# A change to a kernel

A Trainium2 kernel in raw Bass. Each change is traced through the code before it is run; then its result is given, and at the end why.

## The inputs

From the reference program:

~~~python
D_MODEL = 1024
BATCH = 1
SEQ = 256
DEPTH = 2
DEC_BATCH = 1
DEC_SEQ = 512
PAST_LEN = 128
A_HEADS = 4
A_QK_DIM = 64
A_V_DIM = 2 * A_QK_DIM
B_HEADS = 4
B_K_DIM = 64
B_V_DIM = 128
B_GATE_RANK = 16
B_GATE_NORM = 16.0
B_CHUNK = 64
C_HEADS = 4
C_QK_DIM = 128
C_V_DIM = 256
C_CHUNK = 64
C_FGATE_BIAS_LO = 3.0
C_FGATE_BIAS_HI = 6.0
D_FF = 256 * (-(-8 * D_MODEL // (3 * 256)))
Q_BLOCK = 128
EPS = 1e-6
N_EVEN = (DEPTH + 1) // 2
N_ODD = DEPTH // 2
EVEN_IN_SIZES = (A_HEADS * 2 * A_QK_DIM, A_HEADS * 2 * A_QK_DIM, A_HEADS * A_V_DIM,
                 B_HEADS * B_K_DIM, B_HEADS * B_K_DIM, B_HEADS * B_V_DIM, B_HEADS * B_V_DIM, 2 * B_GATE_RANK)
EVEN_IN = sum(EVEN_IN_SIZES)
EVEN_MIX = A_HEADS * A_V_DIM + B_HEADS * B_V_DIM
ODD_IN_SIZES = (C_HEADS * C_QK_DIM, C_HEADS * C_QK_DIM, C_HEADS * C_V_DIM, C_HEADS * C_V_DIM, 4 * C_HEADS)
ODD_IN = sum(ODD_IN_SIZES)
ODD_MIX = C_HEADS * C_V_DIM
kernel_name = 'hybrid_diffattn_gla_mlstm_encoder'
~~~

The reference program's inputs, by name, type and shape:

~~~text
x_prompt: float32 [1, 256, 1024]
x_sample: float32 [1, 512, 1024]
c_prompt: float32 [1, 1024]
c_sample: float32 [1, 1024]
w_mod: float32 [2, 1024, 6144]
b_mod: float32 [2, 6144]
norm1_g: float32 [2, 1024]
norm2_g: float32 [2, 1024]
even_w_in: float32 [1, 1024, 3104]
even_lam_q1: float32 [1, 64]
even_lam_k1: float32 [1, 64]
even_lam_q2: float32 [1, 64]
even_lam_k2: float32 [1, 64]
even_attn_sub_g: float32 [1, 128]
even_gk_w_f: float32 [1, 16, 256]
even_gk_b_f: float32 [1, 256]
even_gk_w_b: float32 [1, 16, 256]
even_gk_b_b: float32 [1, 256]
even_gla_norm_g: float32 [1, 512]
even_w_out: float32 [1, 1024, 1024]
odd_w_in: float32 [1, 1024, 3088]
odd_gate_b: float32 [1, 16]
odd_norm_g: float32 [1, 1024]
odd_w_out: float32 [1, 1024, 1024]
ffn_w_gu: float32 [2, 1024, 5632]
ffn_w_down: float32 [2, 2816, 1024]
final_g: float32 [1024]
~~~

## The kernel

This version passes the check below. Parts that the changes do not touch are left out, as marked.

~~~python
from contextlib import ExitStack, contextmanager
import concourse.bass as bass
from concourse import mybir
F32 = mybir.dt.float32
F32R = mybir.dt.float32r
I32 = mybir.dt.int32
I8 = mybir.dt.int8
BF16 = mybir.dt.bfloat16
ACT = mybir.ActivationFunctionType
ALU = mybir.AluOpType
AX = mybir.AxisListType
P = 128
D = 1024
KD = D // P
DEPTH = 2
SEQS = ((0, 256), (256, 512))
T = 768
TILES = T // P
SEQ_TILES = ((0, 2), (2, 4))
SEQ_OF_TILE = (0, 0, 1, 1, 1, 1)
EPS = 1e-6
FF = 2816
FT = FF // P
FG_TILES = (8, 8, 6)
FG = len(FG_TILES)
FG_FIRST = (0, 8, 16)
UNIT = 256
SLOT = KD * P
SLOTS = 4
A_HEADS, A_QK, A_V = 4, 64, 128
B_HEADS, B_K, B_V, B_RANK, B_NORM, CHUNK = 4, 64, 128, 16, 16.0, 64
C_HEADS, C_QK, C_V = 4, 128, 256
NCH = T // CHUNK
SLOPES = tuple(2.0 ** (-8.0 * (h + 1) / A_HEADS) for h in range(A_HEADS))
LAM_INIT = 0.2
MODT = 6 * KD
Y_PAIRS = (2, 3, 1, 0)
MOD_FIRST = 2 * D
MOD_BLOCK = 512
MOD_KS = 2
MOD_PARTS = KD // MOD_KS
SH1, SC1, G1, SH2, SC2, G2 = (i * KD for i in range(6))
FLOAT_MAX = 3.4028234663852886e38
NARROW_E, NARROW_O = 2 * B_RANK, 4 * C_HEADS
BAND = 896
ODD_TOKENS = (("cv", 0), ("cv", 1), ("co", 0), ("cv", 2), ("cv", 3), ("co", 1), ("co", 2), ("co", 3))
DZ = 896
class Unit:
# ... lines 49 to 62 stand in the diff
        if l % 2 == 0:
            for name, count, kind, ks in (("bqk", 4, "feature", KD), ("lowrank", 1, "narrow", KD), ("bv", 2, "token", KD),
                                          ("aq", 4, "feature", KD), ("ak", 4, "feature", KD), ("bg", 2, "token", KD),
                                          ("av", 2, "token", KD), ("outb", KD, "feature", KD // 2), ("outa", KD, "feature", KD // 2)):
                add(f"{name}{l}", range(count), kind, ks)
        else:
            for name, count, kind in (("cq", 4, "feature"), ("gates", 1, "narrow"), ("ck", 4, "feature")):
                add(f"{name}{l}", range(count), kind)
            for name, head in ODD_TOKENS:
                add(f"{name}{l}", (head,), "token")
            add(f"out{l}", range(KD), "feature")
        for g in range(FG):
            add(f"gu{l}{g}", range(2 * FG_TILES[g]), "feature")
            add(f"down{l}{g}", range(KD), "feature", FG_TILES[g])
    return units
def build(nc, w, outs):
    units = plan_units()
    phase = {}
    for u in units:
        phase.setdefault(u.name, []).append(u)
    ctx = ExitStack()
    with ctx:
        cursor = [(nc.sbuf_base + 31) // 32 * 32]
        def at(name, offset, shape, dt=F32):
            return nc.alloc_sbuf_tensor_at(name, shape, dt, offset=offset)
        def region(nbytes):
            start = cursor[0]
            cursor[0] = start + (nbytes + 31) // 32 * 32
            assert cursor[0] <= nc.sbuf_usable_end, cursor[0]
            return start
        def own(name, shape, dt=F32):
            n = {F32: 4, F32R: 4, I32: 4, I8: 1, BF16: 2}[dt]
            for d in shape[1:]:
                n *= d
            return at(name, region(n), shape, dt)
        ROW = T * 4
        KB = 1024
        X = region(KD * ROW)
        x = at("x", X, [P, KD, T])
        x_kept = nc.dram_tensor("x_kept", (P, KD * T), F32, kind="Internal").ap()
        R = region(SLOTS * SLOT * 4)
        W = region(SLOTS * SLOT * 4)
        raw = at("raw", R, [P, SLOTS * SLOT])
        w_lo = at("w_lo", R, [P, SLOTS * SLOT], F32R)
        w_hi = at("w_hi", W, [P, SLOTS * SLOT], F32R)
# ... lines 108 to 110 left out
        Z = region(90 * KB)
# ... lines 112 to 116 left out
        x_rows = at("x_rows", Z + 24 * KB, [P, TILES, D])
        square = [at(f"square{b}", Z + (2 * GT + b) * ROW, [P, T]) for b in range(2)]
        square_sum = at("square_sum", Z + (2 * GT + 2) * ROW, [P, T])
        rstd_diag = at("rstd_diag", Z + 57 * KB, [P, TILES, P])
        normed = [at(f"normed{b}", Z + 76 * KB + b * ROW, [P, T]) for b in range(2)]
        y_rows = at("y_rows", Z + 24 * KB, [P, TILES, D])
        y = at("y", H, [P, KD, T])
        early_raw = [at(f"early_raw{b}", Z + (12 + 4 * b) * KB, [P, MOD_KS, MOD_BLOCK]) for b in range(2)]
        early_acc = [at(f"early_acc{b}", Z + (8, 20)[b] * KB, [P, 2, MOD_BLOCK]) for b in range(2)]
        late_raw = [at(f"late_raw{b}", Z + (60 + 4 * b) * KB, [P, MOD_KS, MOD_BLOCK]) for b in range(2)]
        late_acc = [at(f"late_acc{b}", Z + (68 + 4 * b) * KB, [P, 2, MOD_BLOCK]) for b in range(2)]
        turned_acc = at("turned_acc", Z + 86 * KB, [P, 2 * MOD_BLOCK])
# ... lines 129 to 161 left out
        z_av = at("z_av", Z + 24 * KB, [P, 2, TILES, UNIT])
        z_b = at("z_b", X, [P, 4, T])
        z_bv = at("z_bv", Z + 48 * KB, [P, 2, TILES, UNIT])
        z_bg = at("z_bg", Z + 36 * KB, [P, 2, TILES, UNIT])
        low = at("low", F, [2 * B_RANK, T])
        q_e = [at(f"q_e{c}", Z + 60 * KB + c * ROW, [P, T]) for c in range(4)]
        k_e = [at(f"k_e{c}", Z + 72 * KB + c * ROW, [P, T]) for c in range(4)]
        kd_tok = [at(f"kd_tok{c}", Z + 36 * KB + c * ROW, [P, TILES, P]) for c in range(4)]
        kd = [at(f"kd{c}", Z + 36 * KB + c * ROW, [P, T]) for c in range(4)]
        gt1 = at("gt1", Z + 24 * KB, [P, T])
        gt2 = at("gt2", Z + 24 * KB + ROW, [P, T])
        gt3 = at("gt3", Z + 24 * KB + 2 * ROW, [P, T])
        restart = [at(f"restart{d}", Z + 24 * KB + 3 * ROW + d * T * 2, [P, T], BF16) for d in range(2)]
        states = at("states", X, [P, 4, NCH, B_V])
        att_sum = [at(f"att_sum{b}", Z + 24 * KB + b * 512, [P, P]) for b in range(2)]
        att = [[at(f"att{b}{d}", Z + 25 * KB + (2 * b + d) * 512, [P, P]) for d in range(2)] for b in range(2)]
        junk_e = at("junk_e", Z + 27 * KB, [P, P])
        decay = own("decay", [P, 4, NCH])
        def o_b(t, h):
            return q_e[2 * (h % 2) + h // 2][:, t * P:(t + 1) * P]
        def o_a(t, h):
            return z_a[:, h, t * P:(t + 1) * P]
        turned_hi = [at(f"turned_hi{h}", Z + (A_HEADS + h) * ROW, [P, T], F32R) for h in range(A_HEADS)]
        turned_lo = [at(f"turned_lo{h}", Z + h * ROW, [P, T], F32R) for h in range(A_HEADS)]
        turned_hi += [at(f"turned_hi{4 + h}", Z + 48 * KB + h * ROW, [P, T], F32R) for h in range(B_HEADS)]
        turned_lo += [at(f"turned_lo{4 + h}", Z + 60 * KB + (2 * (h % 2) + h // 2) * ROW, [P, T], F32R) for h in range(B_HEADS)]
        SPARE = Z + 84 * KB
        band = at("band", SPARE, [P, BAND])
        band_i = at("band_i", Z + 72 * KB, [P, BAND], I32)
        neg_max = at("neg_max", SPARE + 4 * BAND, [P, 24, 2])
        denom = at("denom", SPARE + 4 * BAND + 192, [P, 24, 2])
        recip = at("recip", SPARE + 4 * BAND + 384, [P, 24, 2])
        junk = at("junk", SPARE + 4 * BAND + 576, [P, 256])
        biased = [[at(f"biased{b}{c}", Z + (72 + 2 * (2 * b + c)) * KB, [P, 512]) for c in range(2)] for b in range(2)]
        diff = [at(f"diff{b}", Z + (80 + 2 * b) * KB, [P, 512]) for b in range(2)]
        probs = [[at(f"probs{b}{c}", Z + (36 + 2 * (2 * b + c)) * KB, [P, 512]) for c in range(2)] for b in range(2)]
        diff_t = [at(f"diff_t{b}", Z + (44 + 2 * b) * KB, [P, 4, P]) for b in range(2)]
        z_o = at("z_o", Z, [P, 2 * C_HEADS, T])
        h_o = at("h_o", Z, [P, C_HEADS, TILES, C_V])
        z_cv = at("z_cv", Z + 24 * KB, [P, C_HEADS, TILES, C_V + 1])
        odd_hi = at("odd_hi", Z + 24 * KB, [P, KD, T], F32R)
        odd_lo = at("odd_lo", Z, [P, KD, T], F32R)
        QKB = (4 * 512 + 2 * 256) * 4
        qk = [[at(f"qk{b}_{i}", X + b * QKB + (i * 1024 if i < 2 else 2048 + (i - 2) * 2048),
                  [P, 256 if i < 2 else 512]) for i in range(TILES)] for b in range(2)]
        tri_cols = [256, 128, 512, 384, 256, 128]
        TRI = sum(tri_cols)
        def tri_len(d, i):
            first, n = SEQ_TILES[SEQ_OF_TILE[i]]
            return (first + n - i) * P if d == 0 else (i - first + 1) * P
        def tri_off(d, i):
            return sum(tri_len(d, k) for k in range(i))
        O = Z + 24 * KB + 24 * (C_V + 1) * 4
        weights = [at(f"weights{d}", O + d * TRI * 4, [P, TRI]) for d in range(2)]
        diag = [at("diag0", X + 2 * QKB, [P, DZ]), at("diag1", O + 2 * TRI * 4, [P, DZ])]
        small = O + 2 * TRI * 4 + DZ * 4
        norm2 = at("norm2", small, [P, 2])
        rnorm2 = at("rnorm2", small + 32, [P, 2])
        junk_o = at("junk_o", small + 64, [P, C_V])
        z_co = at("z_co", small + 64 + 4 * C_V, [P, C_HEADS, TILES, C_V])
# ... lines 222 to 227 stand in the diff
        def seq(ap, s):
# ... lines 229 to 235 stand in the diff
        fold_ready = sem("fold_ready")
        sums_ready = sem("sums_ready")
        hi_ready = sem("hi_ready")
        unit_split = sem("unit_split")
        mod_full = sem("mod_full")
        mod_ready = sem("mod_ready")
        group_full = sem("group_full")
        free_act = sem("free_act")
        free_dve = sem("free_dve")
        c_loaded = sem("c_loaded")
        consts_loaded = sem("consts_loaded")
        late_loaded = sem("late_loaded")
        x_loaded = sem("x_loaded")
        pool_made = sem("pool_made")
        cols_full = sem("cols_full")
        cols_done = sem("cols_done")
        c_ready = sem("c_ready")
        dve_step = sem("dve_step")
        acc_step = [sem(f"acc_step{s}") for s in range(2)]
        act_step = sem("act_step")
        sq_ready = sem("sq_ready")
        sq_summed = sem("sq_summed")
        mean_full = sem("mean_full")
        mean_ready = sem("mean_ready")
        root_ready = sem("root_ready")
        rdiag_ready = sem("rdiag_ready")
        rstd_full = sem("rstd_full")
        normed_ready = sem("normed_ready")
        h_hi_ready = sem("h_hi_ready")
        h_ready = sem("h_ready")
        silu_ready = sem("silu_ready")
        act_hi_ready = sem("act_hi_ready")
        act_ready = sem("act_ready")
        tr_full = sem("tr_full")
        tr_free = sem("tr_free")
        y_scaled = sem("y_scaled")
        root_inverse = sem("root_inverse")
        y_ready = sem("y_ready")
        stored = sem("stored")
        lam_loaded = sem("lam_loaded")
        lam_dot = sem("lam_dot")
        lam_exp = sem("lam_exp")
# ... lines 278 to 321 left out
        fb_full = sem("fb_full")
        diag_zero = sem("diag_zero")
        rows_zero = sem("rows_zero")
        diag_ready = sem("diag_ready")
        decay_used = sem("decay_used")
        w_ready = sem("w_ready")
        pv_full = sem("pv_full")
        den_ready = sem("den_ready")
        ho_first = sem("ho_first")
        ho_ready = sem("ho_ready")
        ho_squared = sem("ho_squared")
        groups_of = {"feature": 1, "narrow": 1, "token": TILES}
        g = 0
        for u in units:
            u.g0 = g
            g += groups_of[u.kind]
            u.g1 = g
        groups_before = {name: us[0].g0 for name, us in phase.items()}
        taken = {"act": 0, "dve": 0, "silu": 0}
        bank_user = {}
        tokens = 0
        features = 0
        for u in units:
            base = u.name.rstrip("0123456789")
            if base in ("out", "outa", "outb", "down", "gates"):
                by = "dve"
            elif base == "gu":
                by = ("silu", "dve")[u.n % 2]
            else:
                by = "act"
            pairs = 3 if base in ("gu", "down") else 2
            u.pair = (0 if u.n == 0 and pairs == 3 else features) % pairs
            features = u.pair + 1
            u.banks = [(tokens + m) % 4 for m in range(TILES)]
            if u.kind == "token":
                tokens += TILES
            u.free, u.before = [], []
            for m in range(groups_of[u.kind]):
                keys = (u.banks[m],) if u.kind == "token" else (2 * u.pair, 2 * u.pair + 1)
                u.before.append(sorted({bank_user[key] for key in keys if key in bank_user}))
                taken[by] += 1
                u.free.append((by, taken[by]))
# ... lines 364 to 373 stand in the diff
            u.loaded = loads[u.raw]
        hidden_before = {(l, k): l * FT + FG_FIRST[k] for l in range(DEPTH) for k in range(FG)}
        BEFORE_ODD, ALL_NORMED = 2 * KD, KD
        h_before = {(l, i): KD * (2 * l + i) for l in range(DEPTH) for i in range(2)}
        T_ATT = {t: SEQS[SEQ_OF_TILE[t]][1] for t in range(TILES)}
        ATT_ITERS = [(t, h) for h in range(A_HEADS) for t in range(TILES)]
        COMBOS = [(d, p) for d in range(2) for p in range(2)]
        def seq_chunks(s):
            first, n = SEQS[s][0] // CHUNK, SEQS[s][1] // CHUNK
            return first, n
        STATE_GROUPS = []
        for step in range(SEQS[1][1] // CHUNK - 1):
            for d in range(2):
                group = []
                for p in range(2):
                    for s in range(2):
                        first, n = seq_chunks(s)
                        if step < n - 1:
                            of = first + step if d == 0 else first + n - 1 - step
                            group.append((2 * d + p, of, of + 1 if d == 0 else of - 1, step == 0))
                STATE_GROUPS.append(group)
        states_before = [sum(len(g) for g in STATE_GROUPS[:k]) for k in range(len(STATE_GROUPS) + 1)]
        step_of = {(c, to): i for i, (c, of, to, _) in enumerate(x for g in STATE_GROUPS for x in g)}
        B_ITERS = [(t, 2 * p + m) for p in range(2) for t in range(TILES) for m in range(2)]
        LATE = 16 * 6
# ... lines 399 to 409 stand in the diff
            return r[:, 0:n], hi[:, 0:n], lo[:, 0:n]
        splittable = {}
        for u in units:
            splittable.setdefault(-1 if u.prior is None else u.prior, []).append(u)
        def mean_bank(n):
            return bank[6 if 0 < n < 4 else 0]
        def mod_column(l, c):
            return bank[7][:, (l * MODT + c) * 2:(l * MODT + c) * 2 + 2]
        MOD_BLOCKS = [(l, c) for l in range(DEPTH) for c in range(MOD_FIRST if l == 0 else 0, 6 * D, MOD_BLOCK)]
        MOD_ORDER = [(b, part) for b in range(len(MOD_BLOCKS)) for part in range(MOD_PARTS)]
        first_blocks = [b for b, (l, c) in enumerate(MOD_BLOCKS) if l == 0]
        wide = [at(f"wide{k}", H + k * 8192 if k < 3 else (W, W + 8192, Z, Z + 8192, Z + 16384)[k - 3], [P, MOD_FIRST])
                for k in range(KD)]
        def slots_of(u):
            return 2 * TILES if u.kind == "token" else 2
        mods_at, sums_at, done_at = {}, {}, {}
        EARLY = 6 * MOD_PARTS
        spread = []
        for name, n, count in (("bqk0", 0, 2), ("bqk0", 1, 3), ("bqk0", 2, 2), ("bqk0", 3, 3), ("lowrank0", 0, 2),
                               ("bv0", 0, 4), ("bv0", 1, 4), ("aq0", 0, 2), ("aq0", 1, 2)):
            u = phase[name][n]
            spread += [(u.i, (2 * k + 1) * slots_of(u) // (2 * count)) for k in range(count)]
        assert len(spread) == EARLY
        more = [u.i for l, g in ((0, 0), (0, 1)) for u in phase[f"gu{l}{g}"] + phase[f"down{l}{g}"]][1:]
        n1 = len(MOD_ORDER) - EARLY
        spread += [(more[k * (len(more) - 4) // n1], 0) for k in range(n1)]
        for m, (i, slot) in enumerate(spread):
            mods_at.setdefault((i, slot), []).append(m)
            b, part = MOD_ORDER[m]
            if part == MOD_PARTS - 1:
                sums_at.setdefault(i + 1, []).append(b)
                done_at.setdefault(i + 2, []).append(b)
        assert all(len(b) == 1 for b in sums_at.values())
        def mod_raw(m):
            return (early_raw if m < EARLY else late_raw)[m % 2]
        N_EARLY = EARLY // MOD_PARTS
        def fold_bank(b):
            return bank[7][:, 256 + b % 2 * 32:256 + (b % 2 + 1) * 32]
        def mod_acc(b):
            return (early_acc if b * MOD_PARTS < EARLY else late_acc)[b % 2]
        ATT_PLAN = []
        for j in range(30):
            ATT_PLAN.append(("round", j))
# ... lines 453 to 456 left out
        def place(name, n, slots):
            u = phase[name][n]
            for slot in slots:
                steps_at[u.i, slot] = steps_at.get((u.i, slot), 0) + 1
        for n in range(2):
            place("bv0", n, (2, 5, 8, 11))
        for n, slots in enumerate(((0, 1), (1,), (0, 1), (0,))):
            place("aq0", n, slots)
# ... lines 465 to 504 left out
        def _(sp):
            sp.dma_start(c_rows[0:8, :], w["c_prompt"].rearrange("l (c p) -> (l c) p", p=P)).then_inc(c_loaded, 16)
            sp.dma_start(c_rows[8:16, :], w["c_sample"].rearrange("l (c p) -> (l c) p", p=P)).then_inc(c_loaded, 16)
            def load(u, parts):
                if u.prior is not None:
                    sp.wait_ge(group_full, units[u.prior].g1)
                for dst, src in parts:
                    sp.dma_start(dst, src).then_inc(raw_loaded[u.raw], 16)
            def columns(name, src, first, width=None, only=None):
                for u in phase[name] if only is None else (only,):
                    c = width or u.slots * P
                    half = u.ks // 2
                    dst = slot_of(raw, u)[:, 0:u.ks * c].rearrange("p (k c) -> p k c", k=u.ks)
                    load(u, [(dst[:, k:k + half, :], src[:, k:k + half, first + u.n * c:first + (u.n + 1) * c])
                             for k in (0, half)])
            def gu(l, g):
                src = rows(w["ffn_w_gu"][l])
                for u in phase[f"gu{l}{g}"]:
                    c = u.n % 2 * FF + (FG_FIRST[g] + u.n // 2) * P
                    dst = slot_of(raw, u).rearrange("p (k c) -> p k c", k=KD)
                    load(u, [(dst[:, k:k + KD // 2, :], src[:, k:k + KD // 2, c:c + P]) for k in (0, KD // 2)])
            def down(l, g):
                ks = FG_TILES[g]
                src = rows(w["ffn_w_down"][l, FG_FIRST[g] * P:(FG_FIRST[g] + ks) * P, :])
                for u in phase[f"down{l}{g}"]:
                    dst = slot_of(raw, u)[:, 0:ks * P].rearrange("p (k c) -> p k c", k=ks)
# ... lines 531 to 535 left out
            for l in range(DEPTH):
                if l % 2 == 0:
                    src = rows(w["even_w_in"][l // 2])
                    columns(f"bqk{l}", src, 1536)
                    columns(f"lowrank{l}", src, 3072, NARROW_E)
# ... lines 541 to 547 left out
                else:
                    src = rows(w["odd_w_in"][l // 2])
                    columns(f"cq{l}", src, 0)
                    columns(f"gates{l}", src, 3072, NARROW_O)
# ... lines 552 to 565 left out
        def _(pool):
# ... lines 567 to 589 left out
                                    ).then_inc(fold_ready, 1)
            for g in range(1, 4):
                pool.wait_ge(fold_ready, g + 1)
                nc.gpsimd.affine_select(out=fold[:].rearrange("p (a b) -> p a b", b=32), in_=fold[:].rearrange("p (a b) -> p a b", b=32),
                                        compare_op=ALU.not_equal, fill=1.0, base=-32 * g, pattern=[[0, 4], [-1, 32]], channel_multiplier=1
                                        ).then_inc(fold_ready, 1)
            tri = [junk[:, 0:P], junk[:, P:2 * P]]
            nc.gpsimd.memset(junk[:], 0.0).then_inc(pool_made, 1)
            pool.wait_ge(pool_made, 5)
            for d in range(2):
                for c in range(2):
                    q = slice(c * CHUNK, (c + 1) * CHUNK)
                    nc.gpsimd.memset(tri[d][q, q], 1.0).then_inc(pool_made, 1)
            pool.wait_ge(pool_made, 9)
            nc.gpsimd.affine_select(out=tri[0], in_=tri[0], compare_op=ALU.is_ge, fill=0.0, base=0,
                                    pattern=[[1, P]], channel_multiplier=-1).then_inc(pool_made, 1)
            nc.gpsimd.affine_select(out=tri[1], in_=tri[1], compare_op=ALU.is_ge, fill=0.0, base=0,
                                    pattern=[[-1, P]], channel_multiplier=1).then_inc(pool_made, 1)
            pool.wait_ge(pool_made, 11)
            nc.gpsimd.tensor_copy(mask_fwd[:], tri[0]).then_inc(pool_made, 1)
            nc.gpsimd.tensor_copy(mask_bwd[:], tri[1]).then_inc(pool_made, 1)
            nc.gpsimd.iota(band_i[:], pattern=[[-1, BAND]], base=384, channel_multiplier=1).then_inc(pool_made, 1)
            for a in range(4):
                pool.dma_start(gate_b[32 * a:32 * a + C_HEADS, :], w["odd_gate_b"][0, a * C_HEADS:(a + 1) * C_HEADS].unsqueeze(1)
                              ).then_inc(late_loaded, 16)
            pool.dma_start(gk_w[0:B_RANK, 0, :], w["even_gk_w_f"][0]).then_inc(late_loaded, 16)
            pool.dma_start(gk_w[B_RANK:2 * B_RANK, 1, :], w["even_gk_w_b"][0]).then_inc(late_loaded, 16)
            def mod_loads(first, stop):
                for m in range(first, stop):
                    b, part = MOD_ORDER[m]
                    l, c = MOD_BLOCKS[b]
                    if m >= 2:
                        for s in range(2):
                            pool.wait_ge(acc_step[s], MOD_KS * (m - 1))
                    src = rows(w["w_mod"][l])[:, part * MOD_KS:(part + 1) * MOD_KS, c:c + MOD_BLOCK]
                    pool.dma_start(mod_raw(m)[:], src).then_inc(mod_loaded[m % 2], 16)
            pool.wait_ge(mod_full, KD)
            mod_loads(0, EARLY)
            pool.wait_ge(ob_full, len(B_ITERS))
            pool.dma_start(x[:].rearrange("p k t -> p (k t)"), x_kept).then_inc(x_back, 16)
            pool.wait_ge(group_full, groups_before["gu00"])
            mod_loads(EARLY, len(MOD_ORDER))
# ... lines 632 to 637 stand in the diff
            for b in range(2):
                nc.gpsimd.memset(diag[b][:], 0.0).then_inc(diag_zero, 1)
            pool.wait_ge(w_ready, TILES * len(STEPS))
            pool.dma_start(x[:].rearrange("p k t -> p (k t)"), x_kept).then_inc(x_back, 16)
        @block.tensor
        def _(pe):
            mm = nc.tensor.matmul
            transpose = nc.tensor.transpose
            free = {"act": free_act, "dve": free_dve, "silu": silu_ready}
            def wait_free(u, m=0):
                for by, count in u.before[m]:
                    pe.wait_ge(free[by], count)
            def modulate_first(k):
                pe.wait_ge(wide_loaded[k], 16)
                for c in range(4):
                    last = mm(bank[4 + c][0:2, :], c_cols[:, k, :], wide[k][:, c * 512:(c + 1) * 512], start=(k == 0), stop=(k == KD - 1))
                last.then_inc(mod_full, 1)
            def turn_rows():
                pe.wait_ge(row_taken, 4)
                for c in range(2 * KD):
                    last = transpose(mod_column(0, c), mod_row[:, c * P:(c + 1) * P], ident[0:2, 0:2])
                last.then_inc(mod_full, 1)
            def sum_mods(b):
                l, c0 = MOD_BLOCKS[b]
                for s in range(2):
                    pe.wait_ge(acc_step[s], KD * (b + 1))
                pe.wait_ge(mod_ready, b + 1)
                if b >= N_EARLY:
                    pe.wait_ge(fold_ready, 5)
                    pe.wait_ge(sums_ready, b - N_EARLY + 1)
                    mm(fold_bank(b), fold[:], block_sums[:, b % 2, :, :].rearrange("p s c -> p (s c)"), start=True, stop=True
                       ).then_inc(mod_full, 1)
                    return
                for m in range(MOD_BLOCK // P):
                    for s in range(2):
                        last = mm(mod_column(l, c0 // P + m)[:, s:s + 1], mod_acc(b)[:, s, m * P:(m + 1) * P], ones[:, 0:1],
                                  start=True, stop=True)
                last.then_inc(mod_full, 1)
            def norm_sums(n):
                pe.wait_ge(sq_summed, (KD - 2) * (n + 1))
                for t in range(TILES):
                    mm(mean_bank(n)[:, t:t + 1], square_sum[:, t * P:(t + 1) * P], ones[:, 0:1], start=True, stop=True)
# ... lines 680 to 703 left out
            def mix_steps(u, slot, mix):
                if mix is not None:
                    for _ in range(steps_at.get((u.i, slot), 0)):
                        next(mix)
            def feature_tile(u, operand, before=None, mix=None):
                pe.wait_ge(unit_split, u.i + 1)
                wait_free(u)
                for k in range(u.ks):
                    if before:
                        before(k)
                    wk = [slot_of(wt, u)[:, k * P:(k + 1) * P] for wt in (w_hi, w_lo)]
# ... lines 715 to 722 left out
            def two_feature_tiles(us, operand, before, mix=None):
# ... lines 724 to 726 left out
                for k in range(us[0].ks):
                    before(k)
                    for u in us:
                        wk = [slot_of(wt, u)[:, k * P:(k + 1) * P] for wt in (w_hi, w_lo)]
# ... lines 731 to 737 left out
            def after(u):
                for b in sums_at.get(u.i, ()):
# ... lines 740 to 757 left out
            def token_units(us, mix):
                for u in us:
                    pe.wait_ge(unit_split, u.i + 1)
                    for t in range(TILES):
                        wait_free(u, t)
                        for k in range(KD):
                            last = split_product(bank[u.banks[t]][:, 0:UNIT], k, KD,
                                                 [h[:, k, t * P:(t + 1) * P] for h in (h_hi, h_lo)],
                                                 [slot_of(wt, u)[:, k * UNIT:(k + 1) * UNIT] for wt in (w_hi, w_lo)])
# ... lines 767 to 771 left out
            def narrow_unit(name, width):
# ... lines 773 to 775 left out
                for k in range(KD):
                    wk = [slot_of(wt, u)[:, k * width:(k + 1) * width] for wt in (w_hi, w_lo)]
# ... lines 778 to 789 left out
            def mix_even():
# ... lines 791 to 802 left out
                for by, count in phase["lowrank0"][0].free:
# ... lines 804 to 913 left out
                for kind, j in ATT_PLAN:
                    if kind == "turn":
# ... lines 916 to 927 left out
            def mix_odd():
# ... lines 929 to 961 left out
                for step in ODD_PLAN:
                    if step == "columns":
                        pe.wait_ge(rows_exp, 3)
                        for kind, src in enumerate((i_row, m_row)):
                            for t in range(TILES):
                                c = (kind * TILES + t) * GR
                                last = transpose(bank[6][:, c:c + GR], src[:, t * P:(t + 1) * P], ident[0:GR, 0:GR])
                        last.then_inc(ocols_full, 1)
                    elif step[0] == "first":
                        if step[1] == 0:
                            pe.wait_ge(ocols_ready, 1)
                            for by, count in phase["ck1"][-1].free + phase["cq1"][-1].free:
# ... lines 974 to 1020 left out
            narrow_unit("lowrank0", NARROW_E)
# ... lines 1022 to 1026 left out
            feature_units("outb0", operand=turned(4), mix=mix)
            feature_units("outa0", lambda k: pe.wait_ge(mix_lo, B_HEADS + k + 1), turned(0), mix)
            norm_sums(1)
            for g in range(FG):
                feature_units(f"gu0{g}", after_norm(1) if g == 0 else None)
                down_units(0, g)
            norm_sums(2)
            mix = mix_odd()
            feature_units("cq1", after_norm(2))
            narrow_unit("gates1", P)
            feature_units("ck1", mix=mix)
            token_units(odd_units, mix)
            feature_units("out1", lambda k: pe.wait_ge(mix_lo, KD + k + 1), turned_odd, mix)
            norm_sums(3)
            for g in range(FG):
                feature_units(f"gu1{g}", after_norm(3) if g == 0 else None)
                down_units(1, g)
            norm_sums(4)
            for t in range(TILES):
                if t == 3:
                    pe.wait_ge(mean_ready, 5)
                if t >= 4:
                    pe.wait_ge(y_ready, t - 3)
                for f in range(KD):
                    if t == 0:
                        pe.wait_ge(y_scaled, f + 1)
                    last = transpose(bank[2 * Y_PAIRS[t % 4] + f // 4][:, (f % 4) * P:(f % 4 + 1) * P],
                                     y[:, f, t * P:(t + 1) * P], ident[:])
                last.then_inc(tr_full, 1)
        @block.scalar
        def _(act):
            fn = nc.scalar.activation
            steps = [0]
            def link(ins):
                steps[0] += 1
                ins.then_inc(act_step, 1)
                act.wait_ge(act_step, steps[0])
            splits = [0]
            def split_to(i):
                while splits[0] < len(units):
                    u = units[splits[0]]
                    if u.prior is not None and u.prior > i:
# ... lines 1069 to 1074 stand in the diff
                if mix is not None:
                    for _ in range(steps_at.get((u.i, slot), 0)):
                        next(mix)
            def run(us, take, mix=None):
                for u in us:
                    split_to(u.i - 2)
                    if u.kind == "token":
                        for t in range(TILES):
                            mix_steps(u, 2 * t, mix)
                            take(u, t)
                            if t == 2:
                                split_to(u.i - 1)
                            mix_steps(u, 2 * t + 1, mix)
                    else:
                        extra = max((slot for i, slot in steps_at if i == u.i), default=0) > 1
                        for slot in range(KD if extra else 1):
                            mix_steps(u, slot, mix)
                        take(u)
                        if not extra:
                            mix_steps(u, 1, mix)
            def take_features(dest, scale):
                def take(u):
                    act.wait_ge(group_full, u.g1)
                    for s in range(2):
                        last = fn(seq(dest(u.n), s), pair(u.pair)[s], ACT.Copy, scale=scale(u.n))
                    last.then_inc(free_act, 1)
                return take
            def take_tokens(dest, f=ACT.Copy):
                def take(u, t):
                    act.wait_ge(group_full, u.g0 + t + 1)
                    fn(dest(u.n, t), bank[u.banks[t]][:, 0:UNIT], f).then_inc(free_act, 1)
                return take
            def take_low(u):
                act.wait_ge(group_full, u.g1)
                for s in range(2):
                    last = fn(seq(low, s), pair(u.pair)[s][0:NARROW_E, :], ACT.Copy)
                last.then_inc(free_act, 1)
            def take_nothing(u):
                pass
            def square_tile(n, f):
                if f >= 3:
                    act.wait_ge(sq_summed, (KD - 2) * n + f - 2)
                fn(square_sum[:] if f == 0 else square[f % 2][:], x[:, f, :], ACT.Square).then_inc(sq_ready, 1)
# ... lines 1118 to 1124 left out
            def norm(n, i):
                act.wait_ge(mean_ready, n + 1)
                fn(mean_sq[:], mean_sq[:], ACT.Sqrt).then_inc(root_ready, 1)
                if i is None:
# ... lines 1129 to 1158 left out
            def mix_even():
# ... lines 1160 to 1234 left out
                for kind, j in ATT_PLAN:
                    if kind == "turn":
# ... lines 1237 to 1248 left out
            def mix_odd():
# ... lines 1250 to 1273 left out
                for step in ODD_PLAN:
                    if step == "gates":
                        act.wait_ge(free_dve, phase["gates1"][0].free[0][1])
# ... lines 1277 to 1349 left out
            run(phase["lowrank0"], take_low)
# ... lines 1351 to 1364 left out
            run(phase["cq1"], take_features(lambda n: z_o[:, 2 * n, :], lambda n: 1.0))
            run(phase["gates1"], take_nothing)
# ... lines 1367 to 1381 left out
        def _(dve):
# ... lines 1383 to 1389 left out
            def split_to(i):
                while splits[0] < len(units):
                    u = units[splits[0]]
                    if u.prior is not None and u.prior > i:
# ... lines 1394 to 1446 left out
            def run(us, take=None, mix=None):
                for u in us:
                    split_to(u.i - 2)
                    for b in done_at.get(u.i, ()):
# ... lines 1451 to 1454 left out
                    for slot in range(n):
                        for m in mods_at.get((u.i, slot), ()):
# ... lines 1457 to 1461 left out
                        if mix is not None:
                            for _ in range(steps_at.get((u.i, slot), 0)):
                                next(mix)
                        if u.kind == "token" and slot == 5:
# ... lines 1466 to 1519 left out
            def residual(gate, l, n=None):
                def take(u):
                    f = u.n
                    if n is not None and f >= 2:
# ... lines 1524 to 1551 left out
            def mix_even():
# ... lines 1553 to 1640 left out
                    if it >= 2:
                        dve.wait_ge(probs_ready, 2 * (it - 1))
                    for c in range(2):
                        v.tensor_tensor_reduce(biased[it % 2][c][:, 0:n], bank[4 + c][:, 0:n], band[:, u:u + n],
                                               -SLOPES[h], FLOAT_MAX, ALU.add, ALU.min,
                                               neg_max[:, it, c:c + 1]).then_inc(biased_ready, 1)
                def differences(it):
                    t, h = ATT_ITERS[it]
                    n = T_ATT[t]
                    p0, p1 = (probs[it % 2][c][:, 0:n] for c in range(2))
                    dve.wait_ge(probs_ready, 2 * it + 2)
                    link(v.reciprocal(recip[:, it, :], denom[:, it, :]))
                    link(v.tensor_scalar(recip[:, it, 1:2], recip[:, it, 1:2], lam[:, 0:1], None, ALU.mult))
                    link(v.tensor_scalar(p1, p1, recip[:, it, 1:2], None, ALU.mult))
                    if it >= 2:
                        dve.wait_ge(diff_t_full, it - 1)
                    v.scalar_tensor_tensor(diff[it % 2][:, 0:n], p0, recip[:, it, 0:1], p1, ALU.mult, ALU.subtract
                                           ).then_inc(diff_ready, 1)
                def taken(it):
                    t, h = ATT_ITERS[it]
                    dve.wait_ge(oa_full, it + 1)
                    v.tensor_scalar(o_a(t, h), bank[7][:, 0:A_V], 2.0 ** 66, -(2.0 ** 66),
                                    ALU.min, ALU.max).then_inc(oa_taken, 1)
                n = len(ATT_ITERS)
                for kind, j in ATT_PLAN:
                    if kind == "turn":
                        turned_rest(B_HEADS + j, turned_lo[j], pair(2), v_cols[:, SUBG:SUBG + 1], turned_hi[j])
                    else:
                        if 4 <= j < n + 4:
                            taken(j - 4)
                        if j < n:
                            biases(j)
                        if 1 <= j < n + 1:
                            differences(j - 1)
                        if j >= 11 and (j - 11) % 6 == 0:
                            h = (j - 11) // 6
                            dve.wait_ge(oa_squared, TILES * (h + 1))
                            rstd_chain(2 + h, 1.0 / A_V, slice(TILES * h, TILES * (h + 1)))
                            for t in range(TILES):
                                it = TILES * h + t
                                last = v.tensor_scalar(o_a(t, h), o_a(t, h), rstd[:, it:it + 1], None, ALU.mult)
                            last.then_inc(mix_ready, 1)
# ... lines 1683 to 1689 stand in the diff
                    g, o = slice(32 * a, 32 * a + C_HEADS), slice(a // 2 * 32, a // 2 * 32 + C_HEADS)
                    for s in range(2):
                        last = v.tensor_scalar(seq(row[o, :], s), gates_in[s][g, :], gate_b[g, 0:1], None, ALU.add)
                last.then_inc(free_dve, 1)
            def gate_rows():
                dve.wait_ge(rows_soft, 1)
                link(v.scalar_tensor_tensor(lf_row[:], lf_row[:], 0.0, e_row[:], ALU.min, ALU.subtract))
                for d in range(2):
                    g = slice(32 * d, 32 * d + C_HEADS)
                    for s in range(2):
                        r = slice(None) if d == 0 else slice(None, None, -1)
                        last = v.tensor_tensor_scan(seq(m_row[g, :], s)[:, r], seq(lf_row[g, :], s)[:, r],
                                                    seq(i_row[g, :], s)[:, r], 0.0, ALU.add, ALU.max)
                link(last)
                for d in range(2):
                    g = slice(32 * d, 32 * d + C_HEADS)
                    for s in range(2):
                        lf, m, e = (seq(a[g, :], s) for a in (lf_row, m_row, e_row))
                        n = SEQS[s][1]
                        here, before, edge = ((slice(1, n), slice(0, n - 1), slice(0, 1)) if d == 0 else
                                              (slice(0, n - 1), slice(1, n), slice(n - 1, n)))
                        v.tensor_tensor(e[:, here], lf[:, here], m[:, before], ALU.add)
                        last = v.tensor_copy(e[:, edge], lf[:, edge])
                link(last)
                v.tensor_tensor(lf_row[:], e_row[:], m_row[:], ALU.subtract)
                v.tensor_tensor(i_row[:], i_row[:], m_row[:], ALU.subtract).then_inc(rows_m, 1)
            def gate_columns():
                dve.wait_ge(ocols_full, 1)
                columns = bank[6][:, 0:2 * TILES * GR].rearrange("p (n g) -> p n g", g=GR)
                for d in range(2):
                    last = v.tensor_copy(cols_o[:, :, d, :], columns[:, :, 32 * d:32 * d + C_HEADS])
                last.then_inc(ocols_ready, 1)
            def mix_odd():
                def decays(k, i):
                    h, d = STEPS[k]
                    n = k * TILES + i
                    if i == 0:
                        dve.wait_ge(fb_full, k + 1)
                    s = SEQ_OF_TILE[i]
                    first, nt = SEQ_TILES[s]
                    off, m = tri_off(d, i), tri_len(d, i)
                    out = weights[d][:, off:off + m]
# ... lines 1732 to 1840 left out
            run(phase["bqk0"] + phase["lowrank0"])
# ... lines 1842 to 1848 left out
            run(phase["cq1"] + phase["gates1"])
# ... lines 1850 to 1859 left out
def kernel(**inputs):
# ... lines 1861 to 1866 left out
    for name in _INS:
        a = _np.ascontiguousarray(inputs[name])
        arrays[f"in_{name}_dram"] = a
        w[name] = nc.dram_tensor(f"in_{name}_dram", a.shape, _mybir.dt.from_np(a.dtype), kind="ExternalInput").ap()
    for i, (shape, dtype) in enumerate(_OUTS):
        dt = _mybir.dt.from_np(_np.dtype(dtype))
        outs.append(nc.dram_tensor(f"out_{i}_dram", shape, dt, kind="ExternalOutput").ap())
# ... lines 1874 to 1876 left out
~~~

## The check

Each version is built for the chip and then run in the instruction-level simulator with its race detector on. The run must end, and the outputs must be finite and agree with the reference within bounds. A version can fail by a data race, a semaphore race, a deadlock, NaN or inf, wrong values, a read of memory that it has not written, or a refusal by the build. The simulator fills memory that was never written with NaN and refuses most reads of bytes that still belong to an earlier tile. The race detector takes semaphore waits and drains, with what follows from them, as order. Queue order serves between TensorE's matmuls and transposes, except in the row-tile case below; on another engine it does not order a compute instruction's write after an earlier compute instruction's read, whatever the distance. It also counts as data races, when nothing orders them, two engines on one PSUM bank and 32-partition quadrant, reads included; two matmuls from different row tiles of one tiling mode into one bank and quadrant; and two Pool instructions in which different Q7 cores both read or both write the same 16 partitions, the cores being counted from each operand's start partition. A wait on an engine's compute instruction covers its earlier compute instructions. Most reads of SBUF or PSUM bytes last written under another tensor's name are refused, padding included.

## Change 1, to the kernel above

~~~diff
--- before.py
+++ after.py
@@ -49,14 +49,14 @@
     def __init__(self, name, n, i, kind, slots, ks, at):
         self.name, self.n, self.i = name, n, i
         self.kind, self.slots, self.ks, self.at = kind, slots, ks, at
-        self.raw = at % SLOTS
+        self.raw = {"lowrank0": SLOTS, "gates1": SLOTS + 1}.get(name, at % SLOTS)
 def plan_units():
     units, at = [], 0
     def add(name, numbers, kind, ks=KD):
         nonlocal at
         for n in numbers:
-            slots = 2 if kind == "token" else 1
-            at += at % slots
+            slots = {"token": 2, "feature": 1, "narrow": 0}[kind]
+            at += at % slots if slots else 0
             units.append(Unit(name, n, len(units), kind, slots, ks, at))
             at += slots
     for l in range(DEPTH):
@@ -222,6 +222,10 @@
         i_row, lf_row, e_row, m_row = (at(n, small + 64 + 4 * C_V + r * ROW, [GR, T])
                                        for r, n in enumerate(("i_row", "lf_row", "e_row", "m_row")))
         assert small + 64 + 4 * C_V + 24 * KB <= Z + 90 * KB
+        narrow = {"lowrank0": (at("low_raw", Z + 64 * KB, [P, KD * NARROW_E]), at("low_hi", Z + 65 * KB, [P, KD * NARROW_E], F32R),
+                               at("low_lo", Z + 64 * KB, [P, KD * NARROW_E], F32R)),
+                  "gates1": (at("gates_raw", O + TRI * 4 + 4 * KB, [P, KD * NARROW_O]), at("gates_hi", O, [P, SLOT], F32R),
+                             at("gates_part", O + TRI * 4, [P, SLOT], F32R))}
         bank = [ctx.enter_context(nc.psum_tensor(f"bank{i}", [P, 512], F32)) for i in range(8)]
         def pair(g):
             return bank[2 * g][:, 0:256], bank[2 * g + 1][:, 0:512]
@@ -229,7 +233,7 @@
             return ap[:, SEQS[s][0]:SEQS[s][0] + SEQS[s][1]]
         def sem(name):
             return ctx.enter_context(nc.semaphore(name))
-        raw_loaded = [sem(f"raw_loaded{b}") for b in range(SLOTS)]
+        raw_loaded = [sem(f"raw_loaded{b}") for b in range(SLOTS + 2)]
         wide_loaded = [sem(f"wide_loaded{k}") for k in range(KD)]
         mod_loaded = [sem(f"mod_loaded{b}") for b in range(2)]
         row_taken = sem("row_taken")
@@ -364,10 +368,12 @@
                 for key in keys:
                     bank_user[key] = (by, taken[by])
         slot_user = {}
-        loads = [0] * SLOTS
+        loads = [0] * (SLOTS + 2)
         for u in units:
             users = [slot_user[(u.at + k) % SLOTS] for k in range(u.slots) if (u.at + k) % SLOTS in slot_user]
             u.prior = max(users) if users else None
+            if u.name == "gates1":
+                u.prior = phase["cq1"][0].i
             for k in range(u.slots):
                 slot_user[(u.at + k) % SLOTS] = u.i
             loads[u.raw] += 32
@@ -399,11 +405,13 @@
         STEPS = [(h, d) for h in range(C_HEADS) for d in range(2)]
         O_ITERS = [(h, t) for h in range(C_HEADS) for t in range(TILES)]
         def slot_of(tile, u):
+            if u.kind == "narrow":
+                return narrow[u.name][0 if tile is raw else 1 if tile is w_hi else 2][:]
             return tile[:, u.raw * SLOT:u.raw * SLOT + u.slots * SLOT]
         def unit_parts(u):
             r, hi, lo = slot_of(raw, u), slot_of(w_hi, u), slot_of(w_lo, u)
             if u.name.startswith("gates"):
-                r = raw[:, u.raw * SLOT:u.raw * SLOT + KD * NARROW_O].rearrange("p (k a h) -> p k a h", k=KD, a=4)
+                r = r[:, 0:KD * NARROW_O].rearrange("p (k a h) -> p k a h", k=KD, a=4)
                 hi, lo = (wt.rearrange("p (k a h) -> p k a h", k=KD, a=4)[:, :, :, 0:C_HEADS] for wt in (hi, lo))
                 return r, hi, lo
             n = KD * NARROW_E if u.name.startswith("lowrank") else u.ks * P * u.slots
@@ -632,6 +640,7 @@
             pool.wait_ge(mod_full, KD + 1 + len(MOD_BLOCKS))
             pool.wait_ge(x_spilled, 32)
             pool.wait_ge(h_ready, BEFORE_ODD + ALL_NORMED)
+            nc.gpsimd.memset(narrow["gates1"][1][:].bitcast(F32), 0.0).then_inc(rows_zero, 1)
             for row in (i_row, lf_row, m_row):
                 nc.gpsimd.memset(row[:], 0.0).then_inc(rows_zero, 1)
             nc.gpsimd.memset(z_cv[:, :, :, C_V:C_V + 1].rearrange("p h t o -> p (h t o)"), 1.0).then_inc(rows_zero, 1)
@@ -1069,6 +1078,8 @@
                         return
                     act.wait_ge(raw_loaded[u.raw], u.loaded)
                     r, hi, _ = unit_parts(u)
+                    if u.name == "gates1":
+                        act.wait_ge(rows_zero, 1)
                     fn(hi, r, ACT.Copy).then_inc(hi_ready, 1)
                     splits[0] += 1
             def mix_steps(u, slot, mix):
@@ -1683,7 +1694,7 @@
                     yield
             def gate_biases():
                 dve.wait_ge(late_loaded, LATE)
-                dve.wait_ge(rows_zero, 4)
+                dve.wait_ge(rows_zero, 5)
                 dve.wait_ge(group_full, groups_before["gates1"] + 1)
                 gates_in = pair(phase["gates1"][0].pair)
                 for a, row in enumerate((i_row, lf_row, i_row, lf_row)):
~~~

### Trace

1. The diff, hunk by hunk.
 - `Unit.__init__`/`add`: `lowrank0` gets raw index 4, `gates1` raw index 5; narrow units take 0 slots.
 - New tensors: `low_raw`/`low_lo` at Z+64K, `low_hi` at Z+65K; `gates_hi` at O, `gates_part` at O+TRI*4, `gates_raw` 4 KiB above that.
 - `raw_loaded` and `loads` grow from 4 to 6; `gates1.prior` is forced to `cq1[0].i`.
 - `slot_of`/`unit_parts` redirect narrow units to these tensors.
 - Pool: a memset of `gates_hi` with `rows_zero` +1, ahead of the row memsets.
 - ACT: `act.wait_ge(rows_zero, 1)` before the gates copy.
 - DVE: `rows_zero` 4 becomes 5.

2. Slot arithmetic. bqk0 takes at = 0..3. lowrank0 stays at 4 and consumes nothing. bv0[0] is at 4, so slots 0,1 with prior bqk0[1]; bv0[1] is at 6, so slots 2,3 with prior bqk0[3]. The remaining layer-0 counts (aq 4, ak 4, bg 2x2, av 2x2, outb 8, outa 8, gu 16/16/12, down 8 each) are all multiples of 4, so cq1 uses slots 0..3. gates1 takes none and ck1[n] has prior cq1[n]. The odd tokens (16 slots) start aligned, so no pair crosses slot 3.

3. Does zero slots break `users` or the semaphores? For lowrank0 `range(0)` is empty, so prior is None; gates1 gets cq1[0]. `loads[4]` and `loads[5]` each reach 32, matching the two DMAs of 16 in `columns`. Priors stay nondecreasing around the change: cq1..., gates1 = cq1[0], ck1[0] = cq1[0]. The in-order `split_to` therefore does not stall behind a higher prior.

4. Gates addresses. O = Z + 24576 + 24*257*4 = Z+49248. TRI = 1664, so TRI*4 = 6656. `gates_hi` is Z+49248..53344, inside weights0. `gates_part` is Z+55904..60000 and `gates_raw` is Z+60000..60512, inside weights1 (Z+55904..62560). The three are disjoint, and `late_raw` starts at Z+61440, above them.

5. Does the gates load overwrite live data? `rstd_diag` spans Z+58368..61440, so `gates_raw` lies over its tiles 3 and 4. SP issues the load after `sp.wait_ge(group_full, units[u.prior].g1)`, the end of cq1[0]. That product reads every k of h for norm 2, so the `rstd_diag` matmuls precede it, and TensorE completes matmuls in program order. Closed by that wait.

6. Does the Pool memset overwrite live data? If GT is 8, Z+49248 lies in `square`. Pool has already waited `h_ready` at `BEFORE_ODD + ALL_NORMED` = 24, meaning every tile of norm 2 is normalised; squares, sums and `rstd_diag` come before that. The mod wait covers the late buffers too. `z_cv` ends exactly at O, so its ones memset does not touch `gates_hi`.

7. Can ACT deadlock on `rows_zero`? `run(phase["cq1"], ...)` calls `split_to(u.i - 2)`; gates1 becomes eligible at cq1[2]. ACT then holds cq1[2]'s evacuation until Pool's memset. cq1[0] and [1] have been taken, freeing both feature pairs, and cq1[2] and [3] were split earlier, so PE can proceed. Pool needs the mod sums (during layer 0's FFN), `x_spilled` 32 and h 24. The second spill's issue point is left out; nothing printed puts it after cq1. The raw load needs only cq1[0]. No cycle appears.

8. Do the new counts pair up? Pool's increments are now hi, three rows, z_cv: 5. ACT's wait for 1 is met first by the `gates_hi` memset, since one engine issues all five in program order and the Trainium skill's ScalarE/VectorE/GpSimdE queues are strict FIFO ("PSUM — Partial Sum Buffer"). All these instructions span cores in the same partition layout. The DVE wait of 5 still covers the z_cv ones and rows. ACT's strided write after the memset is ordered by its wait.

9. The lowrank buffers. `low_raw` is 256 fp32 = 1 KiB at Z+64K; `low_hi` begins exactly above; `low_lo` overlays raw, as `w_lo` overlays `raw`. The unguarded initial load meets wide (Z..24K), x_rows (24..48K), square/rstd_diag (48..60K), normed (76K on): no overlap among the printed early buffers. Later, q_e[1] (Z+63K..66K) covers it. Its name places it downstream of `low`; `take_low` waits the lowrank `group_full`, so the weights' reads are over before `low` exists. `late_raw` arrives only at gu00. All 256 columns of hi and lo are the unit's n = KD*32, so no padding exists here.

10. Padding of the gates weights. `narrow_unit("gates1", P)` reads `slot_of(wt, u)[:, k * width:(k + 1) * width]` for hi and lo: all 1024 columns. ACT writes only 128 of hi's, `[:, :, :, 0:C_HEADS]`; the other 896 come from the new memset through a bitcast of the same tensor, and PE sees them through rows_zero, hi_ready and unit_split. For `gates_part` no memset is printed. Does anyone write its 896 padding columns?

11. The DVE part of the split is left out. The code before the change gives evidence. There the raw load wrote columns 0..127 of the slot under `raw`, while strided lo writes touch in that range only 0..3, 32..35, 64..67 and 96..99. A full-width read of `w_lo` would then meet columns 4..31 last written under `raw`, which the check refuses. As that version passes, its unseen DVE or matmul lines must deal with lo padding, at least over 0..127, and they reach the tensor through `slot_of`/`unit_parts`. Whether they cover all 1024 columns is not printed; columns above 127 could have been stale `w_lo` data before. This stays open, leaning towards covered. On the hi side stale `w_hi` data sufficed before, which matches the memset being added only there.

12. The lo writer against raw: `gates_raw` is disjoint from `gates_part`, so a strided write cannot clobber unread raw elements. `r[:, 0:KD * NARROW_O]` is 128 columns, the whole of `gates_raw`, and rearranges to 8x4x4.

13. Later reuse. `decays` writes weights0/1 after `dve.wait_ge(fb_full, k + 1)`, a PE increment issued after the gates unit, so the reads of `gates_hi` and `gates_part` are complete. ACT's raw read precedes `hi_ready`, which the lo subtraction must follow. The F32 zero memset is a 4-byte SBUF write and legal on Pool.

14. Weighing. Slot counts, semaphores, address overlaps and the ACT wait close on printed lines. The riskiest new access is PE's full-width read of the gates weights: hi is closed by the memset with `act.wait_ge(rows_zero, 1)`, and lo rests on unseen lines that the earlier version needed in some form. If those write only part of the padding, the first failure would be a refused read of `gates_part`. The forecast is a pass, with that risk kept.

Verdict before the run: it passes the check (chance of passing: 64 in 100).

### Result

The version passed the check. It also gave the right result on a Trainium2 chip.

## Why change 1 passed

A near version read memory that it had not written, or went out of bounds:

~~~text
RuntimeError: Attempt to read data for sbuf tensor gates_hi_212 (id: 169) accessed memory that's potentially conflicting with
  - square0_60 (line 87, 
~~~

From that version to this one:

~~~diff
--- before.py
+++ after.py
@@ -641,4 +641,5 @@
             pool.wait_ge(x_spilled, 32)
             pool.wait_ge(h_ready, BEFORE_ODD + ALL_NORMED)
+            nc.gpsimd.memset(narrow["gates1"][1][:].bitcast(F32), 0.0).then_inc(rows_zero, 1)
             for row in (i_row, lf_row, m_row):
                 nc.gpsimd.memset(row[:], 0.0).then_inc(rows_zero, 1)
@@ -1078,4 +1079,6 @@
                     act.wait_ge(raw_loaded[u.raw], u.loaded)
                     r, hi, _ = unit_parts(u)
+                    if u.name == "gates1":
+                        act.wait_ge(rows_zero, 1)
                     fn(hi, r, ACT.Copy).then_inc(hi_ready, 1)
                     splits[0] += 1
@@ -1692,5 +1695,5 @@
             def gate_biases():
                 dve.wait_ge(late_loaded, LATE)
-                dve.wait_ge(rows_zero, 4)
+                dve.wait_ge(rows_zero, 5)
                 dve.wait_ge(group_full, groups_before["gates1"] + 1)
                 gates_in = pair(phase["gates1"][0].pair)
~~~

The gates weights are read by PE at full width: `wk = [slot_of(wt, u)[:, k * width:(k + 1) * width] for wt in (w_hi, w_lo)]` with `narrow_unit("gates1", P)`, so all 1024 columns of `gates_hi`. ACT's `fn(hi, r, ACT.Copy)` writes only `[:, :, :, 0:C_HEADS]`, 8 x 4 x 4 = 128 of them. The other 896 lie on bytes last written under other names.

The added `nc.gpsimd.memset(narrow["gates1"][1][:].bitcast(F32), 0.0)` writes all 1024 under the name `gates_hi`, and `act.wait_ge(rows_zero, 1)` places ACT's copy after it. Pool's preceding waits, `h_ready` among them, place the memset after norm 2's use of that space.

The near version lacks the memset and ACT's wait, and its DVE waits for a count of 4. Its message names a read of `gates_hi` that conflicts with `square0`: the padding still belonged to the norm's square buffer. The reading instruction is cut off; PE's full-width read is the likely one. The deciding rule is the check's: most reads of SBUF or PSUM bytes last written under another tensor's name are refused, padding included. In the kernel before the change, `slot_of(w_hi, u)` was a slot of the shared `w_hi`, so older weights there bore the same name.

The trace in hindsight. Step 10 decided it: it counted 128 written columns against 1024 read and named the memset as the writer of the other 896; step 8 closed the order with the count of five increments. 

Step 11 rested on left-out lines: the DVE split and the matmul's use of the lo part are not printed, and it left the padding of `gates_part` open. The pass settles that this read is not refused; how those columns are written or avoided stays unprinted. Steps 6, 7 and 9 also leaned on left-out lines (GT, the second spill, the later use of `q_e`); the pass shows no hang and no race there in the simulator, and the chip run gave the right result.

To carry over. When a unit moves from a shared buffer to a tensor of its own, compare the columns its readers take with the columns its writers fill: padding that old data under the shared name used to cover, if it is still read, needs a write under the new name ordered before that read, and a full-width write must also be ordered before the partial write.
